# A change to a kernel

A Trainium2 kernel in Tile for eight cores. Each change is traced through the code before it is run; then its result is given, and at the end why.

## The inputs

From the reference program:

~~~python
D_MODEL = 1024
BATCH = 1
SEQ = 512
DEPTH = 1
DEC_BATCH = 1
DEC_SEQ = 1024
PAST_LEN = 128
GRID_W = 64
HEAD_DIM = 64
RMS_EPS = 1e-6
NEG_INF = -1e30
NA_HEADS = 8
NA_WIN_ROWS = 8
NA_WIN_COLS = 16
NA_COL_BLOCK = 16
NA_KEY_COLS = NA_COL_BLOCK + NA_WIN_COLS
DIFF_HEADS = 4
DIFF_Q_BLOCK = 128
DIL_PAIRS = ((128, 1), (512, 4), (2048, 16))
DIL_GROUPS = 3
DIL_HEADS = 4
DIL_Q_BLOCK = 64
A_W = NA_HEADS * HEAD_DIM
B_QK = DIFF_HEADS * 2 * HEAD_DIM
B_W = DIFF_HEADS * 2 * HEAD_DIM
C_QKV = DIL_GROUPS * DIL_HEADS * HEAD_DIM
C_W = DIL_HEADS * HEAD_DIM
N_BRANCH = 3
IN_SPLITS = (A_W, A_W, A_W, A_W, B_QK, B_QK, B_W, B_W, C_QKV, C_QKV, C_QKV, C_W, N_BRANCH * D_MODEL)
IN_WIDTH = 4 * A_W + 2 * B_QK + 2 * B_W + 3 * C_QKV + C_W + N_BRANCH * D_MODEL
kernel_name = 'hybrid_natten_diff_dilated_encoder'
_drawn_inputs = setup_float32
def setup_float32(seed: int = 0) -> dict:
    key = jax.random.key(0)
    ks = jax.random.split(key, 13)
    f32 = jnp.float32
    nrm = lambda k_, shape: jax.random.normal(k_, shape, dtype=f32)
    return {
        'x_prompt': nrm(ks[0], (BATCH, SEQ, D_MODEL)),
        'x_sample': nrm(ks[1], (DEC_BATCH, DEC_SEQ, D_MODEL)),
        'g_norm': 1.0 + 0.05 * nrm(ks[2], (DEPTH, D_MODEL)),
        'w_in': nrm(ks[3], (DEPTH, D_MODEL, IN_WIDTH)) * D_MODEL ** -0.5,
        'b_gate': 0.1 * nrm(ks[4], (DEPTH, N_BRANCH, D_MODEL)),
        'rpb': 0.1 * nrm(ks[5], (DEPTH, NA_HEADS, 2 * NA_WIN_ROWS - 1, 2 * NA_WIN_COLS - 1)),
        'lam_qk': 0.1 * nrm(ks[6], (DEPTH, 4, HEAD_DIM)),
        'g_diff': 1.0 + 0.05 * nrm(ks[7], (DEPTH, 2 * HEAD_DIM)),
        'w_br_a': nrm(ks[8], (DEPTH, A_W, D_MODEL)) * A_W ** -0.5,
        'w_br_b': nrm(ks[9], (DEPTH, B_W, D_MODEL)) * B_W ** -0.5,
        'w_br_c': nrm(ks[10], (DEPTH, C_W, D_MODEL)) * C_W ** -0.5,
        'w_out': nrm(ks[11], (DEPTH, D_MODEL, D_MODEL)) * D_MODEL ** -0.5,
        'g_final': 1.0 + 0.05 * nrm(ks[12], (D_MODEL,)),
    }
def setup_float32(seed=0):
    import zlib
    import numpy as np
    out = dict(_drawn_inputs(seed))
    spreads = {}
    factors = {'b_gate': 5.637, 'rpb': 8.0, 'g_diff': 4.317}
    for name, (base, spread) in spreads.items():
        noise = np.random.default_rng([zlib.crc32(name.encode()), seed]).standard_normal(out[name].shape)
        drawn = base * np.exp(spread * noise) if base else spread * noise
        out[name] = __import__('jax').numpy.asarray(drawn.astype(out[name].dtype))
    for name, factor in factors.items():
        out[name] = (out[name] * factor).astype(out[name].dtype)
    return out
def setup_inputs():
    return {k: jnp.asarray(v).astype(jnp.bfloat16) for k, v in setup_float32(0).items()}
~~~

## The kernel

This version passes the check below. Parts that the changes do not touch are left out, as marked.

~~~python
import numpy as np
import ml_dtypes
import concourse.bass as bass
from concourse import mybir
from concourse.libnrt import PhysicalAddress
from concourse.replica_groups import get_dma_mask_from_physical, logical_to_physical_core_id
BF = mybir.dt.bfloat16
F32 = mybir.dt.float32
F16 = mybir.dt.float16
AF = mybir.ActivationFunctionType
ALU = mybir.AluOpType
AX = mybir.AxisListType
GROUP = [list(range(8))]
NEG = -1e30
LAM_INIT = 0.2
EPS = 1e-6
def input_shard_spec():
    ax = ("core_a", "core_b", "hbm")
    return {"x_prompt": (None, ax, None), "x_sample": (None, ax, None)}
def _slopes(n):
    return 2.0 ** (-8.0 * np.arange(1, n + 1) / n)
def _table_b():
    out = np.zeros((8, 128, 1792), np.float16)
    a = np.arange(128)[:, None]
    f = np.arange(1792)[None, :]
    for c in range(8):
        out[c] = -_slopes(4)[c // 2] * np.abs(2 * a + (c % 2) - (f - 768))
    return out
# ... lines 29 to 43 left out
A_KINDS = ((0, 0, 8, 16), (0, 12, 0, 16), (8, 12, 4, 16))
A_NK = (256, 384, 384)
A_OFF = (0, 256, 640)
# ... lines 47 to 51 left out
        k0 = 4 if kind == 2 else 0
        nr = A_NK[kind] // 32
        for ci, (cb, ks) in enumerate(((0, 0), (1, 8), (3, 32))):
# ... lines 55 to 65 left out
def _sel_a():
    out = np.zeros((128, 8, 128), np.float32)
    for cb, ks in enumerate((0, 8, 24, 32)):
        for b2 in range(2):
            for rr in range(2):
                for j in range(32):
                    out[64 * rr + ks + j, cb * 2 + b2, 32 * (2 * b2 + rr) + j] = 1.0
    return out.astype(ml_dtypes.bfloat16)
C_QA, C_K0, C_KA, C_ZA, C_KB, C_QB, C_Q1, C_Q0, C_K1, C_K2, C_ZC, C_Q2, C_ZB, C_VB, C_V0, C_VA, C_V1, C_V2 = (
    0, 64, 128, 192, 256, 384, 512, 576, 640, 704, 768, 832, 896, 1024, 1152, 1216, 1280, 1344)
NW = 1408
def kernel(tc, ins, outs):
    nc = tc.nc
    spool = tc.sbuf_pool(name="const", bufs=1)
    wpool = tc.sbuf_pool(name="work", bufs=2)
    ppool = tc.psum_pool(name="ps", bufs=1)
    dpool = tc.tile_pool(name="dr", bufs=1, space=bass.MemoryType.DRAM)
    with spool as sp, wpool as wp, ppool as pp, dpool as dp:
        _body(tc, nc, ins, outs, sp, wp, pp, dp)
def _body(tc, nc, ins, outs, sp, wp, pp, dp):
    V, S, G, T, Y = nc.vector, nc.scalar, nc.gpsimd, nc.tensor, nc.sync
    load = {"v": 0.0, "s": 0.0}
    def evac(out, in_, n, scale=None, fast=False):
        cv = n * (0.6 if fast else 1.1) + 80
        cs = n * 0.87 + 110
        if load["v"] + cv <= load["s"] + cs:
            load["v"] += cv
            if scale is None:
                return V.tensor_copy(out, in_)
            return V.tensor_scalar_mul(out, in_, scale)
        load["s"] += cs
        if scale is None:
            return S.copy(out, in_)
        return S.activation(out, in_, AF.Copy, scale=scale)
    def mm_ps(shape, name, dt=F32):
        return pp.tile(shape, dt, name=name, tag="mm", bufs=2)
    with tc.block(schedule_with_timeline_sim=True):
        eps = sp.tile([128, 1], F32, name="eps")
        V.memset(eps[:], EPS)
        S.activation(eps[:], eps[:], AF.Square)
        xs = sp.tile([128, 1024], BF, name="xs", tag="xs")
        xp = sp.tile([64, 1024], BF, name="xp", tag="xp")
        Y.dma_start(out=xs[:], in_=ins["x_sample"][0])
        Y.dma_start(out=xp[:], in_=ins["x_prompt"][0])
        gn = sp.tile([128, 8], BF, name="gn")
        S.dma_start(out=gn[:], in_=ins["g_norm"][0].rearrange("(k p) -> p k", p=128))
        ident = sp.tile([128, 128], BF, name="ident")
        idt = nc.inline_tensor(np.eye(128, dtype=ml_dtypes.bfloat16), "idt")
        S.dma_start(out=ident[:], in_=idt[:, :])
        lq = sp.tile([128, 4, 64], BF, name="lq")
        S.dma_start(out=lq[:], in_=ins["lam_qk"][0:1].rearrange("o a b -> o (a b)").to_broadcast([128, 256]).rearrange("p (a b) -> p a b", a=4))
        gd = sp.tile([128, 1], BF, name="gd")
        S.dma_start(out=gd[:], in_=ins["g_diff"][0].rearrange("(p o) -> p o", o=1))
        bg = sp.tile([24, 128], BF, name="bg")
        S.dma_start(out=bg[:], in_=ins["b_gate"][0].rearrange("b (k p) -> (b k) p", p=128))
# ... lines 121 to 125 left out
        w1 = sp.tile([128, 8, 1024], BF, name="w1", tag="big3")
        w2 = sp.tile([128, 8, NW - 1024], BF, name="w2", tag="w2")
        def wc(k, col, n):
            return w1[:, k, col:col + n] if col < 1024 else w2[:, k, col - 1024:col - 1024 + n]
        def ldw(col, off, n, reg, mul):
            Y.dma_start(out=wc(slice(None), col, n), in_=win[:, :, bass.ds(reg * mul + off, n)])
        oc = lambda base, g: base + g * 256
        tabB = sp.tile([128, 1792], F16, name="tabB")
# ... lines 134 to 136 left out
        tabC = sp.tile([128, 1152], F32, name="tabC")
        tcc_ = nc.inline_tensor(_table_c(), "tabC_c")
        bias = sp.tile([128, 3, 1024], BF, name="biasA")
        selA = sp.tile([128, 8, 128], BF, name="selA", tag="selA")
        gfb = sp.tile([128, 1024], BF, name="gfb")
        mhalf = sp.tile([128, 1], F32, name="mhalf")
        V.memset(mhalf[:], -0.5)
        giS = sp.tile([128, 8, 128], BF, name="giS", tag="mTs")
        giP = sp.tile([128, 8, 64], BF, name="giP", tag="mTp")
        hS = sp.tile([128, 8, 1024], BF, name="hS", tag="big1")
        hP = sp.tile([128, 8, 512], BF, name="hP", tag="big2")
        id2 = sp.tile([128, 128], BF, name="id2")
        V.tensor_scalar_mul(id2[:], ident[:], 2.0)
        gnf = sp.tile([128, 8], F32, name="gnf")
        V.tensor_copy(gnf[:], gn[:])
        for (xt, n, gi) in ((xs, 128, giS), (xp, 64, giP)):
            ss = wp.tile([128, 1], F32, name="ss0")
            jk = wp.tile([128, 1024], BF, name="jk")
            if n == 64:
                S.activation(jk[0:n, :], xt[:], AF.Square, scale=1.0 / 32, accum_out=ss[0:n, :])
                V.tensor_scalar_add(ss[0:n, :], ss[0:n, :], EPS)
            else:
                V.tensor_tensor_reduce(out=jk[0:n, :], in0=xt[:], in1=xt[:], op0=ALU.mult, op1=ALU.add, scale=1.0 / 1024, scalar=EPS, accum_out=ss[0:n, :])
            rs = wp.tile([128, 1], F32, name="rs0")
            G.tensor_tensor(rs[0:n, :], ss[0:n, :], mhalf[0:n, :], op=ALU.pow)
            dg = wp.tile([128, 128], BF, name="dg")
            V.tensor_scalar_mul(dg[0:n, 0:n], ident[0:n, 0:n], rs[0:n, :])
            for kh in range(2):
                pt = pp.tile([128, 4, n], F32, name="pt0", tag="T", bufs=2)
                for k in range(4):
                    T.matmul(pt[:, k, :], xt[:, (4 * kh + k) * 128:(4 * kh + k + 1) * 128], dg[0:n, 0:n], start=True, stop=True)
                if kh == 0 or n == 64:
                    V.tensor_tensor(gi[:, 4 * kh:4 * kh + 4, :], pt[:], gnf[:, 4 * kh:4 * kh + 4].unsqueeze(2).to_broadcast([128, 4, n]), op=ALU.mult)
                else:
                    for k in range(4):
                        S.activation(gi[:, 4 + k, :], pt[:, k, :], AF.Copy, scale=gnf[:, 4 + k:5 + k])
        with tc.collective(replica_groups=GROUP, shared_outs=[hS[:], hP[:]], sems=3) as cc:
            for sem, ht, gi, ks in ((cc.sems[0], hS, giS, slice(0, 4)), (cc.sems[1], hS, giS, slice(4, 8)), (cc.sems[2], hP, giP, slice(0, 8))):
                inc = cc.remote_dma_broadcast_einops(ht[:, ks, :], gi[:, ks, :], remote_sem=sem, repeat="R p k t -> S p k (R t)")
                cc.wait_inc(sem, inc, acquire=[ht[:, ks, :]])
        warm = pp.tile([128, 512], F32, name="warm", tag="O", bufs=1)
        for _ in range(8):
            T.matmul(warm[:], giS[:, 0, :], giS[:, 0:4, :], start=True, stop=True)
        xrs = sp.tile([128, 1024], BF, name="xrs", tag="xs")
        xrp = sp.tile([128, 512], BF, name="xrp", tag="xp")
        for t in (selA[0:1, 0, 0:1], bias[0:1, 0, 0:1], gfb[0:1, 0:1], xrs[0:1, 0:1], xrs[64:65, 0:1], xrp[0:1, 0:1], xrp[32:33, 0:1], xrp[64:65, 0:1], xrp[96:97, 0:1]):
            G.tensor_copy(t, hS[0:1, 7, 0:1])
        V.tensor_copy(tabC[0:1, 0:1], hS[0:1, 0, 0:1])
        V.tensor_copy(tabB[0:1, 0:1], hS[0:1, 0, 0:1])
# ... lines 186 to 207 left out
        def tables_c():
            Y.dma_start(out=selA[:], in_=sA[:, :, :])
            Y.dma_start(out=bias[:], in_=mk[:, :, :])
        def tables():
            for r in range(8):
                G.dma_start(out=ub[r * 16:(r + 1) * 16, :, :], in_=band[:, :, 7 - r:23 - r, :].rearrange("p c a b -> p c (a b)"))
            for kind in range(3):
                n = A_NK[kind]
                o = 0 if kind == 2 else 128
                bv = bias[:, :, A_OFF[kind]:A_OFF[kind] + n]
                G.tensor_tensor(bv, bv, ub[:, :, o:o + n], op=ALU.add)
        ub = sp.tile([128, 3, 512], BF, name="ub", tag="recvs")
        sA = nc.inline_tensor(_sel_a(), "selA_c")
        band = sp.tile([16, 3, 23, 32], BF, name="band", tag="tg")
        def band_build():
            z = wp.tile([1, 640], BF, name="z640", bufs=1)
            V.memset(z[:], 0.0)
            rpd = dp.tile([1, 640], BF, name="rpd")
            S.dma_start(out=rpd[:], in_=z[:])
            flip = wp.tile([16, 16], BF, name="flip", bufs=1)
# ... lines 228 to 231 left out
            br = wp.tile([16, 15, 48], BF, name="br", bufs=1)
            S.dma_start(out=br[:], in_=bass.AP(tensor=rpd[:].tensor, offset=rpd[:].offset + 64 - 16, ap=[[1, 16], [31, 15], [1, 48]]))
            V.memset(band[:], 0.0)
            for lo, hi in ((0, 10), (10, 15)):
                pf = mm_ps([128, 480], "pfl")
                n = (hi - lo) * 48
                T.matmul(pf[0:16, 0:n], flip[:], br[:, lo:hi, :].rearrange("p a b -> p (a b)"), start=True, stop=True)
                pv = pf[0:16, 0:n].rearrange("p (a b) -> p a b", b=48)
                for ci in range(3):
                    V.tensor_copy(band[:, ci, 4 + lo:4 + hi, :], pv[:, :, 16 - 8 * ci:48 - 8 * ci])
        lprod = sp.tile([128, 2, 64], F32, name="lprod")
        lsum = sp.tile([128, 2], F32, name="lsum")
        V.tensor_tensor(lprod[:], lq[:, 0:4:2, :], lq[:, 1:4:2, :], op=ALU.mult)
        V.tensor_reduce(lsum[:], lprod[:], axis=AX.X, op=ALU.add)
        lexp = sp.tile([128, 2], F32, name="lexp")
        S.activation(lexp[:], lsum[:], AF.Exp)
        nlam = sp.tile([128, 1], F32, name="nlam")
        V.tensor_tensor(nlam[:], lexp[:, 1:2], lexp[:, 0:1], op=ALU.subtract)
        V.tensor_scalar_add(nlam[:], nlam[:], -LAM_INIT)
        gdf = sp.tile([128, 1], F32, name="gdf")
        V.tensor_scalar_mul(gdf[:], gd[:], 0.5 * (1.0 - LAM_INIT))
        bgf = sp.tile([128, 24], F32, name="bgf")
        pbg = pp.tile([128, 24], BF, name="pbg", tag="T", bufs=2)
        T.transpose(pbg[:], bg[:], ident[0:24, 0:24])
        V.tensor_scalar_mul(bgf[:], pbg[:], 0.5)
        sqk = sp.tile([128, 1], F32, name="sqk")
        V.memset(sqk[0:64, :], 0.125)
        V.memset(sqk[64:128, :], 1.0)
        class Seq:
            pass
        seqs = []
        for nm in ("s", "p"):
            q = Seq()
            q.nm = nm
            q.L = 1024 if nm == "s" else 512
            q.h = hS if nm == "s" else hP
            q.per = q.L // 8
            q.own = q.L // 2
# ... lines 270 to 272 left out
        def h_all(q, k, t0, n):
            return q.h[:, k, t0:t0 + n]
        def h_own(q, k, a0, n):
            return q.h[:].rearrange("p k (a two) -> p k a two", two=2)[:, k, a0:a0 + n, bass.ds(par, 1)]
        def silu(out, ps, n, p0, p1):
            th = wp.tile([128, 512], F32, name="th")
            S.activation(th[p0:p1, 0:n], ps, AF.Tanh, scale=0.5)
            V.scalar_tensor_tensor(out, th[p0:p1, 0:n], 1.0, ps, op0=ALU.add, op1=ALU.mult)
            load["v"] += n * 1.1 + 80
            load["s"] += n * 0.87 + 110
        def project(q):
            nm = q.nm
            L, own = q.L, q.own
            pack = sp.tile([128, 8 * L], BF, name="pack" + nm, tag="pack" + nm)
            pad = sp.tile([128, 4 * own], BF, name="pad" + nm)
            at = [0]
            def take(n):
                at[0] += n
                return pack[:, at[0] - n:at[0]]
            q.qak0, q.kb, q.zz = take(L), take(L), take(L)
            q.k12 = take(own)
            lo0 = at[0]
            q.qb1, q.q2p, q.q0p = take(own), take(own), take(own)
            q.zb = take(own)
            q.qb0, q.ka, q.q1p = pad[:, 0:own], pad[:, own:3 * own], pad[:, 3 * own:4 * own]
            for z in (pad[64:128, 0:own], pack[0:64, lo0:lo0 + own], pad[64:128, own:4 * own], pack[0:64, lo0 + own:lo0 + 3 * own]):
                G.tensor_copy(z[0:1, 0:1], giS[0:1, 7, 0:1])
                G.memset(z, 0.0)
            q.vb0 = take(2 * L).rearrange("p (b f) -> p b f", f=256)
            q.va = sp.tile([128, L], BF, name="va" + nm)[:].rearrange("p (g c f) -> p g c f", c=4, f=64)
            def t_all(col, fn):
                for t0 in range(0, q.L, 512):
                    ps = mm_ps([128, 512], "pj")
                    for k in range(8):
                        T.matmul(ps[:], wc(k, col, 128), h_all(q, k, t0, 512), start=(k == 0), stop=(k == 7))
                    fn(ps, t0, 512)
            def t_own(col, fn):
                n = q.own
                ps = mm_ps([128, 512], "pj")
                for k in range(8):
                    T.matmul(ps[:, 0:n], wc(k, col, 128), h_own(q, k, 0, n), start=(k == 0), stop=(k == 7))
                fn(ps, 0, n)
            def f_kaza(ps, t0, n):
                evac(q.ka[0:64, t0:t0 + n], ps[0:64, 0:n], n)
                silu(q.zz[64:128, t0:t0 + n], ps[64:128, 0:n], n, 64, 128)
            def f_zcq2(ps, t0, n):
                silu(q.zz[0:64, 0:n], ps[0:64, 0:n], n, 0, 64)
                evac(q.q2p[64:128, 0:n], ps[64:128, 0:n], n, 0.125)
            def f_qb(ps, t0, n):
                evac(q.qb0[0:64, 0:n], ps[0:64, 0:n], n, 0.125)
                evac(q.qb1[64:128, 0:n], ps[64:128, 0:n], n, 0.125)
            def f_q10(ps, t0, n):
                evac(q.q1p[0:64, 0:n], ps[0:64, 0:n], n, 0.125)
                evac(q.q0p[64:128, 0:n], ps[64:128, 0:n], n, 0.125)
            nb1 = q.own // 256
            q.nb1 = nb1
            q.v1 = sp.tile([128, 2 * nb1, 64], BF, name="v1" + nm)
            nu = q.own // 128
            q.nu = nu
            q.v2 = sp.tile([128, nu, 64], BF, name="v2" + nm)
            def proj_c12():
                t_own(C_K1, lambda ps, t0, n: evac(q.k12[:], ps[:, 0:n], n))
                t_own(C_ZC, f_zcq2)
                t_own(C_Q1, f_q10)
                vt = wp.tile([128, 512], BF, name="vt", tag="hn", bufs=2)
                t_own(C_V1, lambda ps, t0, n: evac(vt[:, 0:n], ps[:, 0:n], n))
                pt = pp.tile([128, 2 * nb1 + nu, 128], BF, name="ptv", tag="T", bufs=2)
                for c in range(2):
                    for b in range(nb1):
                        T.transpose(pt[:, c * nb1 + b, :], vt[:, 0:q.own].rearrange("p (m two) -> p m two", two=2)[:, b * 128:(b + 1) * 128, c], ident[:])
                for u in range(nu):
                    T.transpose(pt[:, 2 * nb1 + u, :], vt[:, 0:q.own].rearrange("p (n u) -> p n u", u=nu)[:, :, u], ident[:])
                evac(q.v1[:], pt[:, 0:2 * nb1, 0:64], 128 * nb1, fast=True)
                evac(q.v2[:], pt[:, 2 * nb1:, 64:128], 64 * nu, fast=True)
            def proj_qak0():
                t_all(C_QA, lambda ps, t0, n: evac(q.qak0[:].rearrange("p (b r c) -> p r b c", b=4, c=16)[:, t0 // 64:t0 // 64 + 8],
                                                   ps[:].rearrange("p (r b c) -> p r b c", b=4, c=16), n, sqk[:]))
            def proj_v():
                for b in range(q.L // 128):
                    ps = mm_ps([128, 256], "pv")
                    for k in range(8):
                        T.matmul(ps[:], h_all(q, k, b * 128, 128), wc(k, C_VB, 256), start=(k == 0), stop=(k == 7))
                    evac(q.vb0[:, b, :], ps[:], 256)
            def proj_qb():
                t_own(C_QB, f_qb)
                t_all(C_KB, lambda ps, t0, n: evac(q.kb[:, t0:t0 + n], ps[:, 0:n], n))
            def proj_zb():
                t_own(C_ZB, lambda ps, t0, n: silu(q.zb[:], ps[:, 0:n], n, 0, 128))
            def proj_a():
                t_all(C_KA, f_kaza)
                ng = q.rows // 4
                for cb in range(4):
                    ps = mm_ps([128, ng, 64], "pv")
                    for b2 in range(2):
                        T.matmul(ps[:], selA[:, cb * 2 + b2, :], q.vb0[:, b2::2, 192:256], start=(b2 == 0), stop=(b2 == 1))
                    evac(q.va[:, :, cb, :], ps[:], 64 * ng)
            q.proj_c12, q.proj_qak0, q.proj_v, q.proj_qb, q.proj_zb, q.proj_a = proj_c12, proj_qak0, proj_v, proj_qb, proj_zb, proj_a
        def softmax(ps, n, tab, m_out, l_out):
            s = wp.tile([128, 1024], F32, name="s", bufs=3)
            V.tensor_tensor_reduce(out=s[:, 0:n], in0=ps, in1=tab, op0=ALU.add, op1=ALU.max, scale=1.0, scalar=-3e38, accum_out=m_out)
            load["v"] += n * 1.05 + 130
            nmx = wp.tile([128, 1], F32, name="nmx", bufs=4)
            V.tensor_scalar_mul(nmx[:], m_out, -1.0)
            P = wp.tile([128, 1024], BF, name="P", bufs=3)
            S.activation(P[:, 0:n], s[:, 0:n], AF.Exp, bias=nmx[:], accum_out=l_out)
            load["s"] += n * 0.87 + 230
            return P
        def transp(P, n):
            nch = n // 128
            pt = pp.tile([128, 8, 128], BF, name="pt", tag="T", bufs=2)
            for j in range(nch):
                T.transpose(pt[:, j, :], P[:, j * 128:(j + 1) * 128], ident[:])
            PT = wp.tile([128, 8, 128], BF, name="PT", bufs=2)
            evac(PT[:, 0:nch, :], pt[:, 0:nch, :], n, fast=True)
            return PT
        def stages(q):
            q.hw = q.own // 8
            q.stage = sp.tile([128, 8, 3 * q.hw], BF, name="stage" + q.nm)
            q.recv = sp.tile([128, 8, 3 * q.hw], BF, name="recv" + q.nm, tag="recv" + q.nm)
            G.tensor_copy(q.stage[0:1, 0, 2 * q.hw:2 * q.hw + 1], giS[0:1, 7, 0:1])
            G.memset(q.stage[0:64, :, 2 * q.hw:3 * q.hw], 0.0)
        def unit(dst, ql, kr, n, tab, vs):
            ps = pp.tile([128, 512], F32, name="sc", tag="S", bufs=3)
            T.matmul(ps[:, 0:n], ql, kr, start=True, stop=True)
            P = softmax(ps[:, 0:n], n, tab, dst[:, 64:65], dst[:, 65:66])
            PT = transp(P, n)
            o = pp.tile([128, 64], F32, name="o", tag="O", bufs=1)
            for j in range(n // 128):
                T.matmul(o[:], PT[:, j, :], vs[j], start=(j == 0), stop=(j == n // 128 - 1))
            evac(dst[:, 0:64], o[:], 64)
        def attend_c12(q):
            nm = q.nm
            q.og = sp.tile([128, 3, q.nb, 66], F32, name="og" + nm)
            o1 = sp.tile([128, 2 * q.nb1, 66], F32, name="o1" + nm)
            o2 = sp.tile([128, q.nu, 66], F32, name="o2" + nm)
            for c in range(2):
                qv = q.q1p.rearrange("p (m two) -> p m two", two=2)[:, :, c]
                kv = q.k12.rearrange("p (m two) -> p m two", two=2)[:, :, c]
                n = q.own // 2
                for b in range(q.nb1):
                    c0 = 512 + 128 - 128 * b
                    unit(o1[:, c * q.nb1 + b, :], qv[:, b * 128:(b + 1) * 128], kv, n, tabC[:, c0:c0 + n],
                         [q.v1[:, c * q.nb1 + j, :] for j in range(q.nb1)])
            t2 = 896 if nm == "s" else 1024
            for u in range(q.nu):
                uv = lambda t: t.rearrange("p (n u) -> p n u", u=q.nu)[:, :, u]
                unit(o2[:, u, :], uv(q.q2p), uv(q.k12), 128, tabC[:, t2:t2 + 128], [q.v2[:, u, :]])
            d1 = dp.tile([q.own, 66], F32, name="d1" + nm)
            d2 = dp.tile([q.own, 66], F32, name="d2" + nm)
            for c in range(2):
                Y.dma_start(out=d1[:].rearrange("(b p two) f -> two p b f", two=2, p=128)[c], in_=o1[:, c * q.nb1:(c + 1) * q.nb1, :])
            Y.dma_start(out=d2[:].rearrange("(n u) f -> n u f", u=q.nu), in_=o2[:])
            Y.dma_start(out=q.og[:, 1, :, :], in_=d1[:].rearrange("(b p) f -> p b f", p=128))
            Y.dma_start(out=q.og[:, 2, :, :], in_=d2[:].rearrange("(b p) f -> p b f", p=128))
        def attend_c0(q):
            for i in range(q.nb):
                lo, hi = max(0, 256 * i - 128), min(q.L, 256 * i + 384)
                c0 = lo - (256 * i - 128)
                unit(q.og[:, 0, i, :], q.q0p[:, i * 128:(i + 1) * 128], q.qak0.rearrange("p (b r c) -> p r b c", b=4, c=16)[:, lo // 64:hi // 64], hi - lo, tabC[:, c0:c0 + hi - lo],
                     [q.vb0[:, j, 128:192] for j in range(lo // 128, hi // 128)])
        def merge_c(q):
            nm, nb, og = q.nm, q.nb, q.og
            M = wp.tile([128, 4], F32, name="cM")
            V.tensor_reduce(M[:, 0:nb], og[:, :, :, 64].rearrange("p g b -> p b g"), axis=AX.X, op=ALU.max)
            d = wp.tile([128, 3, 4], F32, name="cd")
            for g in range(3):
                V.tensor_tensor(d[:, g, 0:nb], og[:, g, :, 64], M[:, 0:nb], op=ALU.subtract)
            e = wp.tile([128, 3, 4], F32, name="ce")
            S.activation(e[:, :, 0:nb], d[:, :, 0:nb], AF.Exp)
            el = wp.tile([128, 3, 4], F32, name="cel")
            V.tensor_tensor(el[:, :, 0:nb], e[:, :, 0:nb], og[:, :, :, 65], op=ALU.mult)
            den = wp.tile([128, 4], F32, name="cden")
            V.tensor_reduce(den[:, 0:nb], el[:, :, 0:nb].rearrange("p g b -> p b g"), axis=AX.X, op=ALU.add)
            V.reciprocal(den[:, 0:nb], den[:, 0:nb])
            V.tensor_scalar_mul(den[:, 0:nb], den[:, 0:nb], 0.5)
            y = wp.tile([128, 4, 64], F32, name="cy")
            t = wp.tile([128, 4, 64], F32, name="ct")
            yb = sp.tile([128, nb, 128], BF, name="cyb" + nm)
            G.memset(yb[:, :, 64:128], 0.0)
            for g in range(3):
                V.tensor_tensor(e[:, g, 0:nb], e[:, g, 0:nb], den[:, 0:nb], op=ALU.mult)
                V.tensor_tensor((y if g == 0 else t)[:, 0:nb, :], og[:, g, :, 0:64], e[:, g, 0:nb].unsqueeze(2).to_broadcast([128, nb, 64]), op=ALU.mult)
                if g:
                    V.tensor_tensor((y if g == 1 else yb)[:, 0:nb, 0:64], y[:, 0:nb, :], t[:, 0:nb, :], op=ALU.add)
            load["v"] += 2500
            pt = pp.tile([128, 4, 128], BF, name="ptc", tag="T", bufs=2)
            for i in range(nb):
                T.transpose(pt[:, i, :], yb[:, i, :], ident[:])
            V.tensor_tensor(q.stage[0:64, :, q.hw:2 * q.hw], pt[0:64, 0:nb, :].rearrange("p b (s a) -> p (b s) a", a=q.hw),
                            q.zz[0:64, 0:q.own].rearrange("p (s a) -> p s a", a=q.hw), op=ALU.mult)
        yas = [sp.tile([128, 128], BF, name="ya%d" % i) for i in range(2)]
        yat = [0]
        for y in yas:
            G.memset(y[:, 0:64], 0.0)
        def attend_a(q):
            for kind, q0, k0 in (((1, 0, 0), (2, 8, 4)) if q.nm == "s" else ((0, 0, 0),)):
                n = A_NK[kind]
                nr = n // 32
                for cb in range(4):
                    ks = (0, 8, 24, 32)[cb]
                    ci = (0, 1, 1, 2)[cb]
                    ps = pp.tile([128, 512], F32, name="sc", tag="S", bufs=3)
                    ql = q.qak0[:, cb * q.rows * 16 + q0 * 16:cb * q.rows * 16 + q0 * 16 + 128]
                    kr = q.ka.rearrange("p (r c) -> p r c", c=64)[:, k0:k0 + nr, ks:ks + 32]
                    T.matmul(ps[:, 0:n], ql, kr, start=True, stop=True)
                    st = wp.tile([128, 4], F32, name="sta", bufs=4)
                    P = softmax(ps[:, 0:n], n, bias[:, ci, A_OFF[kind]:A_OFF[kind] + n], st[:, 0:1], st[:, 1:2])
                    PT = transp(P, n)
                    V.reciprocal(st[:, 2:3], st[:, 1:2])
                    V.tensor_scalar_mul(st[:, 2:3], st[:, 2:3], 0.5)
                    o = pp.tile([128, 64], F32, name="o", tag="O", bufs=1)
                    for j in range(n // 128):
                        T.matmul(o[:], PT[:, j, :], q.va[:, k0 // 4 + j, cb, :], start=(j == 0), stop=(j == n // 128 - 1))
                    y = yas[yat[0] % 2]
                    yat[0] += 1
                    evac(y[:, 64:128], o[:], 64, st[:, 2:3])
                    pt = pp.tile([128, 128], BF, name="pta", tag="T", bufs=2)
                    T.transpose(pt[:], y[:], ident[:])
                    zin = q.zz[64:128, :].rearrange("p (r c) -> p r c", c=64)[:, q0:q0 + 8, cb * 16:cb * 16 + 16]
                    hw = q.hw
                    if q.nm == "s":
                        dst = q.stage[64:128, q0 // 2:q0 // 2 + 4, hw:3 * hw].rearrange("p s (w c) -> p s w c", c=64)[:, :, :, cb * 16:cb * 16 + 16]
                        V.tensor_tensor(dst, pt[64:128, :].rearrange("p (s w c) -> p s w c", w=2, c=16), zin.rearrange("p (s w) c -> p s w c", w=2), op=ALU.mult)
                    else:
                        dst = q.stage[64:128, :, hw + cb * 16:hw + cb * 16 + 16]
                        V.tensor_tensor(dst, pt[64:128, :].rearrange("p (s c) -> p s c", c=16), zin, op=ALU.mult)
                    load["v"] += 500
        def attend_b(q, before_gate):
            L = q.L
            before_gate()
            for i in range(q.nb):
                st = wp.tile([128, 16], F32, name="stb", bufs=3)
                ss = []
                pss = {}
                for hf in range(L // 512):
                    for m in range(2):
                        ps = pp.tile([128, 512], F32, name="sc", tag="S", bufs=3)
                        pss[m, hf] = ps
                        T.matmul(ps[:], (q.qb0, q.qb1)[m][:, i * 128:(i + 1) * 128], q.kb[:, hf * 512:hf * 512 + 512], start=True, stop=True)
                        if hf == 0:
                            ss.append(wp.tile([128, 1024], F32, name="s", bufs=3))
                        f0 = 768 - 256 * i + hf * 512
                        V.tensor_tensor_reduce(out=ss[m][:, hf * 512:hf * 512 + 512], in0=ps[:], in1=tabB[:, f0:f0 + 512], op0=ALU.add, op1=ALU.max,
                                               scale=1.0, scalar=(-3e38 if hf == 0 else st[:, m:m + 1]), accum_out=st[:, m + 2 * hf:m + 2 * hf + 1])
                        load["v"] += 680
                mo = 2 * (L // 512 - 1)
                V.tensor_scalar_mul(st[:, 4:6], st[:, mo:mo + 2], -1.0)
                Ps = []
                for m in range(2):
                    P = wp.tile([128, 1024], BF, name="P", bufs=3)
                    S.activation(P[:, 0:L], ss[m][:, 0:L], AF.Exp, bias=st[:, 4 + m:5 + m], accum_out=st[:, 6 + m:7 + m])
                    load["s"] += L * 0.87 + 230
                    Ps.append(P)
                V.reciprocal(st[:, 8:10], st[:, 6:8])
                V.scalar_tensor_tensor(st[:, 10:11], st[:, 6:7], nlam[:], st[:, 9:10], op0=ALU.mult, op1=ALU.mult)
                W = wp.tile([128, 1024], BF, name="W", bufs=2)
                V.scalar_tensor_tensor(W[:, 0:L], Ps[1][:, 0:L], st[:, 10:11], Ps[0][:, 0:L], op0=ALU.mult, op1=ALU.add)
                load["v"] += L * 1.1 + 400
                PT = transp(W, L)
                o = pp.tile([128, 128], F32, name="ob", tag="O", bufs=1)
                for j in range(L // 128):
                    T.matmul(o[:], PT[:, j, :], q.vb0[:, j, 0:128], start=(j == 0), stop=(j == L // 128 - 1))
                sq = wp.tile([128, 128], F32, name="sq")
                V.tensor_scalar_mul(st[:, 14:15], st[:, 8:9], 128 ** -0.5)
                S.activation(sq[:], o[:], AF.Square, scale=st[:, 14:15], accum_out=st[:, 11:12])
                V.tensor_scalar_add(st[:, 12:13], st[:, 11:12], EPS)
                G.tensor_tensor(st[:, 12:13], st[:, 12:13], mhalf[:], op=ALU.pow)
                V.tensor_tensor(st[:, 13:14], st[:, 12:13], st[:, 8:9], op=ALU.mult)
                y = wp.tile([128, 128], BF, name="yb")
                evac(y[:], o[:], 128, st[:, 13:14])
                pt = pp.tile([128, 128], BF, name="ptb", tag="T", bufs=2)
                T.transpose(pt[:], y[:], ident[:])
                nd = 128 // q.hw
                V.scalar_tensor_tensor(q.stage[:, i * nd:(i + 1) * nd, 0:q.hw], pt[:].rearrange("p (s a) -> p s a", a=q.hw), gdf[:],
                                       q.zb[:, i * 128:(i + 1) * 128].rearrange("p (s a) -> p s a", a=q.hw), op0=ALU.mult, op1=ALU.mult)
        def exchange(q):
            with tc.collective(replica_groups=GROUP, shared_outs=[q.recv[:]], sems=1) as cc:
                (r,) = cc.sems
                inc = cc.remote_dma_broadcast_einops(q.recv[:], q.stage[:], remote_sem=r, rearrange="R p S f -> S p R f")
                cc.wait_inc(r, inc, acquire=[q.recv[:]])
            hw = q.hw
            q.a2 = sp.tile([128, 4, 2 * hw], BF, name="a2" + q.nm)
            q.c2 = sp.tile([128, 4, hw], BF, name="c2" + q.nm)
            for e in range(2):
                half = slice(64 * e, 64 * e + 64)
                Y.dma_start(out=q.a2[half, :, :], in_=q.recv[64:128, e::2, hw:3 * hw])
                Y.dma_start(out=q.c2[half, :, :], in_=q.recv[0:64, 4 * e:4 * e + 4, hw:2 * hw])
        gall = sp.tile([128, 8, 192], BF, name="gall")
        tg = sp.tile([128, 24, 192], BF, name="tg", tag="tg")
        def gates():
            V.tensor_copy(gall[:, :, 0:128].rearrange("p k (two a) -> p k a two", two=2), giS[:].rearrange("p k (a two) -> p k a two", two=2))
            V.tensor_copy(gall[:, :, 128:192].rearrange("p k (two a) -> p k a two", two=2), giP[:].rearrange("p k (a two) -> p k a two", two=2))
            wgx = sp.tile([128, 4, 8, 256], BF, name="wgx", tag="big1")
            for c in range(24):
                ps = mm_ps([128, 192], "pg")
                if c % 2 == 0:
                    if 6 <= c < 14:
                        wg = wgx[:, c // 2 - 3]
                    else:
                        wg = wp.tile([128, 8, 256], BF, name="wg", bufs=3)
                    if c < 6:
                        G.tensor_copy(wg[0:1, 0, 0:1], qs.kb[0:1, 0:1])
                    Y.dma_start(out=wg[:], in_=win[:, :, 6656 + c * 128:6656 + c * 128 + 256])
                for k in range(8):
                    T.matmul(ps[:], wg[:, k, (c % 2) * 128:(c % 2) * 128 + 128], gall[:, k, :], start=(k == 0), stop=(k == 7))
                S.activation(tg[:, c, :], ps[:], AF.Tanh, bias=bgf[:, c:c + 1], scale=0.5)
        def branches(q, wa, wb):
            hw = q.hw
            n = 2 * hw
            g0 = 0 if q.nm == "s" else 128
            per = 4
            mT = q.mT = sp.tile([128, 8, n], BF, name="mT" + q.nm, tag="mT" + q.nm)
            for grp in range(8 // per):
                pa = pp.tile([128, per, n], F32, name="pa", tag="S", bufs=3)
                pc = pp.tile([128, per, n], F32, name="pc", tag="S", bufs=3)
                pb = pp.tile([128, per, n], F32, name="pb", tag="S", bufs=3)
                for jj in range(per):
                    d = (grp * per + jj) * 128
                    for r in range(4):
                        T.matmul(pa[:, jj, :], wa[:, r, d:d + 128], q.a2[:, r, :].rearrange("p (a two) -> p two a", two=2), start=(r == 0), stop=(r == 3))
                    for r in range(2):
                        T.matmul(pc[:, jj, :], wa[:, 4 + r, d:d + 128], q.c2[:, 2 * r:2 * r + 2, :], start=(r == 0), stop=(r == 1))
                for jj in range(per):
                    d = (grp * per + jj) * 128
                    for h in range(4):
                        T.matmul(pb[:, jj, :], wb[:, h, d:d + 128], q.recv[:, 2 * h:2 * h + 2, 0:hw], start=(h == 0), stop=(h == 3))
                ms = []
                for bi, pz in enumerate((pa, pb, pc)):
                    mt = wp.tile([128, per, n], BF, name="mg%d" % bi)
                    V.scalar_tensor_tensor(mt[:], tg[:, bi * 8 + grp * per:bi * 8 + grp * per + per, g0:g0 + n], 1.0, pz[:], op0=ALU.add, op1=ALU.mult)
                    ms.append(mt)
                V.tensor_tensor(ms[0][:], ms[0][:], ms[1][:], op=ALU.add)
                V.tensor_tensor(mT[:, grp * per:(grp + 1) * per, :], ms[0][:], ms[2][:], op=ALU.add)
        def output(q, wo, gfb, gfp, xrs, xrp):
            n = 2 * q.hw
            mT = q.mT
            ssf = wp.tile([128, 4], F32, name="ssf")
            jk = wp.tile([128, 1024], BF, name="jk")
            xg = wp.tile([128, 512], F32, name="th")
            cs = (slice(0, 512), slice(512, 1024))
            def square(hf, ps):
                S.activation(jk[0:n, cs[hf]], ps, AF.Square, scale=1.0 / 32, accum_out=ssf[0:n, hf:hf + 1])
            def rstd():
                V.scalar_tensor_tensor(ssf[0:n, 2:3], ssf[0:n, 0:1], 4 * EPS, ssf[0:n, 1:2], op0=ALU.add, op1=ALU.add)
                G.tensor_tensor(ssf[0:n, 3:4], ssf[0:n, 2:3], mhalf[0:n, :], op=ALU.pow)
            if q.nm == "s":
                fo = sp.tile([128, 1024], BF, name="fos", tag="selA")
                for hf in range(2):
                    ps = mm_ps([128, 512], "pw")
                    T.matmul(ps[:], id2[:], xrs[:, cs[hf]], start=True, stop=False)
                    for k in range(8):
                        T.matmul(ps[:], mT[:, k, :], wo[:, k, cs[hf]], start=False, stop=(k == 7))
                    square(hf, ps[:])
                    if hf == 0:
                        V.tensor_tensor(xg[:], ps[:], gfb[:, cs[0]], op=ALU.mult)
                rstd()
                S.activation(fo[:, cs[0]], xg[:], AF.Copy, scale=ssf[:, 3:4])
                V.scalar_tensor_tensor(fo[:, cs[1]], ps[:], ssf[:, 3:4], gfb[:, cs[1]], op0=ALU.mult, op1=ALU.mult)
            else:
                fo = sp.tile([128, 512], BF, name="fop", tag="recvs")
                pw = mm_ps([128, 512], "pw")
                pz = [pw[64 * hf:64 * hf + 64, :] for hf in range(2)]
                for hf in range(2):
                    T.matmul(pz[hf], id2[:, 64 * hf:64 * hf + 64], xrp[:], start=True, stop=False)
                for k in range(8):
                    for hf in range(2):
                        T.matmul(pz[hf], mT[:, k, :], wo[:, k, cs[hf]], start=False, stop=(k == 7))
                S.activation(jk[:, cs[0]], pw[:], AF.Square, scale=1.0 / 32, accum_out=ssf[:, 0:1])
                for hf in range(2):
                    V.tensor_copy(ssf[64 * hf:64 * hf + 64, 1:2], ssf[64 - 64 * hf:128 - 64 * hf, 0:1])
                V.scalar_tensor_tensor(ssf[:, 2:3], ssf[:, 0:1], 4 * EPS, ssf[:, 1:2], op0=ALU.add, op1=ALU.add)
                G.tensor_tensor(ssf[:, 3:4], ssf[:, 2:3], mhalf[:], op=ALU.pow)
                V.tensor_tensor(xg[:, 0:256], pw[:, 256:512], gfp[:, 256:512], op=ALU.mult)
                V.scalar_tensor_tensor(fo[:, 0:256], pw[:, 0:256], ssf[:, 3:4], gfp[:, 0:256], op0=ALU.mult, op1=ALU.mult)
                S.activation(fo[:, 256:512], xg[:, 0:256], AF.Copy, scale=ssf[:, 3:4])
            return fo
        def deliver():
            quarters = [slice(256 * c, 256 * c + 256) for c in range(4)]
            evs = sp.tile([128, 8, 1024], BF, name="evs", tag="big1")
            evp = sp.tile([128, 8, 512], BF, name="evp", tag="packp")
            with tc.collective(replica_groups=GROUP, shared_outs=[evs[:], evp[:]], sems=6) as cc:
                for q in (qs, qp):
                    fo = fos if q is qs else output(q, *big[2:])
                    if q is qs:
                        parts = [(lambda r, c=c: evs[:, r, c], fo[:, c], sem) for c, sem in zip(quarters, cc.sems)]
                    else:
                        parts = [(lambda r, h=h: evp[h, r, :], fo[h, :], sem) for h, sem in ((slice(0, 64), cc.sems[4]), (slice(64, 128), cc.sems[5]))]
                    for arm in tc.SwitchCoreId([mybir.EngineType.Pool]):
                        rank = arm.logical % 8
                        phys = [logical_to_physical_core_id(arm.logical - rank + c, arm.node_id_4) for c in range(8)]
                        to = PhysicalAddress.from_phys(phys[0], node_id=arm.node_id_4)
                        masks = [get_dma_mask_from_physical(p, phys[0]) for p in phys]
                        arrive = sum(bin(m).count("1") for m in masks[1:])
                        for ev, src, sem in parts:
                            if rank:
                                cc.remote_dma(ev(rank), src, remote_sem=sem, pid=to.pnc, routing_id=to.rid, dma_engine_mask=masks[rank])
                        if rank == 0:
                            if q is qs:
                                cc.wait_entry_barrier(synchronizes=[])
                            for ev, src, sem in parts:
                                cc.wait_inc(sem, arrive, acquire=[ev(slice(1, 8))])
                    S.copy((evs if q is qs else evp)[:, 0, :], fo[:])
                    with tc.If(pid == 0):
                        if q is qs:
                            out = outs[1][0].rearrange("(r a two) d -> two a r d", r=8, two=2)
                            for c in quarters:
                                for two in range(2):
                                    Y.dma_start(out=out[two][:, :, c], in_=evs[two * 64:(two + 1) * 64, :, c])
                        else:
                            out = outs[0][0].rearrange("(r a two) (hf d) -> hf two a r d", r=8, two=2, hf=2)
                            for hf in range(2):
                                for two in range(2):
                                    o = 64 * hf + two * 32
                                    Y.dma_start(out=out[hf, two], in_=evp[o:o + 32, :, :])
        def big_weights():
            wa = sp.tile([128, 6, 1024], BF, name="wa", tag="big3")
            Y.dma_start(out=wa[:, 0:4, :], in_=ins["w_br_a"][0].rearrange("(k p) c -> p k c", p=128))
            for e in range(2):
                Y.dma_start(out=wa[64 * e:64 * e + 64, 4:6, :], in_=ins["w_br_c"][0, 128 * e:128 * e + 128, :].rearrange("(k p) c -> p k c", p=64))
            wb = sp.tile([128, 4, 1024], BF, name="wb", tag="big2")
            Y.dma_start(out=wb[:], in_=ins["w_br_b"][0].rearrange("(k p) c -> p k c", p=128))
            wo = sp.tile([128, 8, 1024], BF, name="wo", tag="packs")
            V.tensor_copy(wo[0:1, 0, 0:1], tg[0:1, 6, 0:1])
            Y.dma_start(out=wo[:], in_=ins["w_out"][0].rearrange("(k p) c -> p k c", p=128))
            Y.dma_start(out=gfb[:], in_=ins["g_final"].rearrange("(o d) -> o d", o=1).to_broadcast([128, 1024]))
            gfp = sp.tile([128, 512], BF, name="gfp", tag="w2")
            for hf in range(2):
                Y.dma_start(out=gfp[64 * hf:64 * hf + 64, :], in_=ins["g_final"][hf * 512:hf * 512 + 512].rearrange("(o d) -> o d", o=1).to_broadcast([64, 512]))
            src = ins["x_sample"][0].rearrange("(a two) d -> two a d", two=2)
            for two in range(2):
                Y.dma_start(out=xrs[two * 64:two * 64 + 64, :], in_=src[two])
            src = ins["x_prompt"][0].rearrange("(a two) (hf d) -> hf two a d", two=2, hf=2)
            for hf in range(2):
                for two in range(2):
                    Y.dma_start(out=xrp[64 * hf + two * 32:64 * hf + two * 32 + 32, :], in_=src[hf, two])
            return wa, wb, wo, gfb, gfp, xrs, xrp
        qs, qp = seqs
        stages(qs)
        stages(qp)
        project(qs)
        project(qp)
        qs.proj_qb()
        tables_c()
        band_build()
        tables()
        qs.proj_v()
        attend_b(qs, qs.proj_zb)
        qs.proj_c12()
        attend_c12(qs)
        qs.proj_qak0()
        attend_c0(qs)
        qs.proj_a()
        attend_a(qs)
        qp.proj_qb()
        qp.proj_v()
        merge_c(qs)
        exchange(qs)
        qp.proj_c12()
        attend_c12(qp)
        attend_b(qp, qp.proj_zb)
        qp.proj_qak0()
        qp.proj_a()
        attend_a(qp)
        attend_c0(qp)
        merge_c(qp)
        exchange(qp)
        gates()
        big = big_weights()
        branches(qs, *big[0:2])
        fos = output(qs, *big[2:])
        branches(qp, *big[0:2])
    deliver()
~~~

## The check

Each version is built for the chip and then run in the instruction-level simulator with its race detector on. The run must end, and the outputs must be finite and agree with the reference within bounds. A version can fail by a data race, a semaphore race, a deadlock, NaN or inf, wrong values, a read of memory that it has not written, or a refusal by the build. The simulator fills memory that was never written with NaN and refuses most reads of bytes that still belong to an earlier tile. Tile gives a tile its slot at its first write; tiles of one tag take their slots in the order in which the code first writes them, while other ready work may be reordered; a deadlock over slots is found when the kernel is built. The race detector takes semaphore waits and drains, with what follows from them, as order. Queue order serves between TensorE's matmuls and transposes, except in the row-tile case below; on another engine it does not order a compute instruction's write after an earlier compute instruction's read, whatever the distance. It also counts as data races, when nothing orders them, two engines on one PSUM bank and 32-partition quadrant, reads included; two matmuls from different row tiles of one tiling mode into one bank and quadrant; and two Pool instructions in which different Q7 cores both read or both write the same 16 partitions, the cores being counted from each operand's start partition. A wait on an engine's compute instruction covers its earlier compute instructions. Most reads of SBUF or PSUM bytes last written under another tensor's name are refused, padding included.

## Change 1, to the kernel above

~~~diff
--- before.py
+++ after.py
@@ -174,9 +174,9 @@
             for sem, ht, gi, ks in ((cc.sems[0], hS, giS, slice(0, 4)), (cc.sems[1], hS, giS, slice(4, 8)), (cc.sems[2], hP, giP, slice(0, 8))):
                 inc = cc.remote_dma_broadcast_einops(ht[:, ks, :], gi[:, ks, :], remote_sem=sem, repeat="R p k t -> S p k (R t)")
                 cc.wait_inc(sem, inc, acquire=[ht[:, ks, :]])
-        warm = pp.tile([128, 512], F32, name="warm", tag="O", bufs=1)
+        obank = pp.tile([128, 4, 128], F32, name="obank", tag="O", bufs=1)
         for _ in range(8):
-            T.matmul(warm[:], giS[:, 0, :], giS[:, 0:4, :], start=True, stop=True)
+            T.matmul(obank[:].rearrange("p a b -> p (a b)"), giS[:, 0, :], giS[:, 0:4, :], start=True, stop=True)
         xrs = sp.tile([128, 1024], BF, name="xrs", tag="xs")
         xrp = sp.tile([128, 512], BF, name="xrp", tag="xp")
         for t in (selA[0:1, 0, 0:1], bias[0:1, 0, 0:1], gfb[0:1, 0:1], xrs[0:1, 0:1], xrs[64:65, 0:1], xrp[0:1, 0:1], xrp[32:33, 0:1], xrp[64:65, 0:1], xrp[96:97, 0:1]):
@@ -257,6 +257,17 @@
         sqk = sp.tile([128, 1], F32, name="sqk")
         V.memset(sqk[0:64, :], 0.125)
         V.memset(sqk[64:128, :], 1.0)
+        ring = {"o": 0, "t": 0}
+        def o_slot(w):
+            ring["o"] += 1
+            return obank[:, ring["o"] % 4, 0:w]
+        tbank = [pp.tile([128, 8, 128], BF, name="tbank%d" % i, tag="T", bufs=2) for i in range(2)]
+        def t_slot(n):
+            if n > 4:
+                ring["t"] += ring["t"] % 2
+            at = ring["t"] % 4
+            ring["t"] += 2 if n > 4 else 1
+            return tbank[at // 2][:, 4 * (at % 2):4 * (at % 2) + n, :]
         class Seq:
             pass
         seqs = []
@@ -336,7 +347,7 @@
                 t_own(C_Q1, f_q10)
                 vt = wp.tile([128, 512], BF, name="vt", tag="hn", bufs=2)
                 t_own(C_V1, lambda ps, t0, n: evac(vt[:, 0:n], ps[:, 0:n], n))
-                pt = pp.tile([128, 2 * nb1 + nu, 128], BF, name="ptv", tag="T", bufs=2)
+                pt = t_slot(2 * nb1 + nu)
                 for c in range(2):
                     for b in range(nb1):
                         T.transpose(pt[:, c * nb1 + b, :], vt[:, 0:q.own].rearrange("p (m two) -> p m two", two=2)[:, b * 128:(b + 1) * 128, c], ident[:])
@@ -379,7 +390,7 @@
             return P
         def transp(P, n):
             nch = n // 128
-            pt = pp.tile([128, 8, 128], BF, name="pt", tag="T", bufs=2)
+            pt = t_slot(nch)
             for j in range(nch):
                 T.transpose(pt[:, j, :], P[:, j * 128:(j + 1) * 128], ident[:])
             PT = wp.tile([128, 8, 128], BF, name="PT", bufs=2)
@@ -396,10 +407,10 @@
             T.matmul(ps[:, 0:n], ql, kr, start=True, stop=True)
             P = softmax(ps[:, 0:n], n, tab, dst[:, 64:65], dst[:, 65:66])
             PT = transp(P, n)
-            o = pp.tile([128, 64], F32, name="o", tag="O", bufs=1)
+            o = o_slot(64)
             for j in range(n // 128):
-                T.matmul(o[:], PT[:, j, :], vs[j], start=(j == 0), stop=(j == n // 128 - 1))
-            evac(dst[:, 0:64], o[:], 64)
+                T.matmul(o, PT[:, j, :], vs[j], start=(j == 0), stop=(j == n // 128 - 1))
+            evac(dst[:, 0:64], o, 64)
         def attend_c12(q):
             nm = q.nm
             q.og = sp.tile([128, 3, q.nb, 66], F32, name="og" + nm)
@@ -455,7 +466,7 @@
                 if g:
                     V.tensor_tensor((y if g == 1 else yb)[:, 0:nb, 0:64], y[:, 0:nb, :], t[:, 0:nb, :], op=ALU.add)
             load["v"] += 2500
-            pt = pp.tile([128, 4, 128], BF, name="ptc", tag="T", bufs=2)
+            pt = t_slot(4)
             for i in range(nb):
                 T.transpose(pt[:, i, :], yb[:, i, :], ident[:])
             V.tensor_tensor(q.stage[0:64, :, q.hw:2 * q.hw], pt[0:64, 0:nb, :].rearrange("p b (s a) -> p (b s) a", a=q.hw),
@@ -480,22 +491,22 @@
                     PT = transp(P, n)
                     V.reciprocal(st[:, 2:3], st[:, 1:2])
                     V.tensor_scalar_mul(st[:, 2:3], st[:, 2:3], 0.5)
-                    o = pp.tile([128, 64], F32, name="o", tag="O", bufs=1)
+                    o = o_slot(64)
                     for j in range(n // 128):
-                        T.matmul(o[:], PT[:, j, :], q.va[:, k0 // 4 + j, cb, :], start=(j == 0), stop=(j == n // 128 - 1))
+                        T.matmul(o, PT[:, j, :], q.va[:, k0 // 4 + j, cb, :], start=(j == 0), stop=(j == n // 128 - 1))
                     y = yas[yat[0] % 2]
                     yat[0] += 1
-                    evac(y[:, 64:128], o[:], 64, st[:, 2:3])
-                    pt = pp.tile([128, 128], BF, name="pta", tag="T", bufs=2)
-                    T.transpose(pt[:], y[:], ident[:])
+                    evac(y[:, 64:128], o, 64, st[:, 2:3])
+                    pt = t_slot(1)[:, 0, :]
+                    T.transpose(pt, y[:], ident[:])
                     zin = q.zz[64:128, :].rearrange("p (r c) -> p r c", c=64)[:, q0:q0 + 8, cb * 16:cb * 16 + 16]
                     hw = q.hw
                     if q.nm == "s":
                         dst = q.stage[64:128, q0 // 2:q0 // 2 + 4, hw:3 * hw].rearrange("p s (w c) -> p s w c", c=64)[:, :, :, cb * 16:cb * 16 + 16]
-                        V.tensor_tensor(dst, pt[64:128, :].rearrange("p (s w c) -> p s w c", w=2, c=16), zin.rearrange("p (s w) c -> p s w c", w=2), op=ALU.mult)
+                        V.tensor_tensor(dst, pt[64:128].rearrange("p (s w c) -> p s w c", w=2, c=16), zin.rearrange("p (s w) c -> p s w c", w=2), op=ALU.mult)
                     else:
                         dst = q.stage[64:128, :, hw + cb * 16:hw + cb * 16 + 16]
-                        V.tensor_tensor(dst, pt[64:128, :].rearrange("p (s c) -> p s c", c=16), zin, op=ALU.mult)
+                        V.tensor_tensor(dst, pt[64:128].rearrange("p (s c) -> p s c", c=16), zin, op=ALU.mult)
                     load["v"] += 500
         def attend_b(q, before_gate):
             L = q.L
@@ -529,21 +540,21 @@
                 V.scalar_tensor_tensor(W[:, 0:L], Ps[1][:, 0:L], st[:, 10:11], Ps[0][:, 0:L], op0=ALU.mult, op1=ALU.add)
                 load["v"] += L * 1.1 + 400
                 PT = transp(W, L)
-                o = pp.tile([128, 128], F32, name="ob", tag="O", bufs=1)
+                o = o_slot(128)
                 for j in range(L // 128):
-                    T.matmul(o[:], PT[:, j, :], q.vb0[:, j, 0:128], start=(j == 0), stop=(j == L // 128 - 1))
+                    T.matmul(o, PT[:, j, :], q.vb0[:, j, 0:128], start=(j == 0), stop=(j == L // 128 - 1))
                 sq = wp.tile([128, 128], F32, name="sq")
                 V.tensor_scalar_mul(st[:, 14:15], st[:, 8:9], 128 ** -0.5)
-                S.activation(sq[:], o[:], AF.Square, scale=st[:, 14:15], accum_out=st[:, 11:12])
+                S.activation(sq[:], o, AF.Square, scale=st[:, 14:15], accum_out=st[:, 11:12])
                 V.tensor_scalar_add(st[:, 12:13], st[:, 11:12], EPS)
                 G.tensor_tensor(st[:, 12:13], st[:, 12:13], mhalf[:], op=ALU.pow)
                 V.tensor_tensor(st[:, 13:14], st[:, 12:13], st[:, 8:9], op=ALU.mult)
                 y = wp.tile([128, 128], BF, name="yb")
-                evac(y[:], o[:], 128, st[:, 13:14])
-                pt = pp.tile([128, 128], BF, name="ptb", tag="T", bufs=2)
-                T.transpose(pt[:], y[:], ident[:])
+                evac(y[:], o, 128, st[:, 13:14])
+                pt = t_slot(1)[:, 0, :]
+                T.transpose(pt, y[:], ident[:])
                 nd = 128 // q.hw
-                V.scalar_tensor_tensor(q.stage[:, i * nd:(i + 1) * nd, 0:q.hw], pt[:].rearrange("p (s a) -> p s a", a=q.hw), gdf[:],
+                V.scalar_tensor_tensor(q.stage[:, i * nd:(i + 1) * nd, 0:q.hw], pt.rearrange("p (s a) -> p s a", a=q.hw), gdf[:],
                                        q.zb[:, i * 128:(i + 1) * 128].rearrange("p (s a) -> p s a", a=q.hw), op0=ALU.mult, op1=ALU.mult)
         def exchange(q):
             with tc.collective(replica_groups=GROUP, shared_outs=[q.recv[:]], sems=1) as cc:
@@ -732,13 +743,13 @@
         attend_b(qp, qp.proj_zb)
         qp.proj_qak0()
         qp.proj_a()
-        attend_a(qp)
         attend_c0(qp)
-        merge_c(qp)
-        exchange(qp)
         gates()
         big = big_weights()
         branches(qs, *big[0:2])
         fos = output(qs, *big[2:])
+        attend_a(qp)
+        merge_c(qp)
+        exchange(qp)
         branches(qp, *big[0:2])
     deliver()
~~~

### Trace

1. The hunks, in order.
   - `warm` becomes `obank` [128,4,128] F32, tag "O", bufs=1, written by the same eight matmuls.
   - `o_slot(w)` hands out columns of `obank`. `tbank` (two [128,8,128] BF tiles, tag "T", bufs=2) and `t_slot(n)` hand out halves or wholes of them.
   - `proj_c12` takes `ptv` from `t_slot(2 * nb1 + nu)`.
   - `transp` takes `pt` from `t_slot(nch)`.
   - `unit` takes `o` from `o_slot(64)`.
   - `merge_c` takes `ptc` from `t_slot(4)`.
   - `attend_a` and `attend_b` take `o` and their last `pt` from the rings.
   - In the main order, `attend_a(qp)`, `merge_c(qp)` and `exchange(qp)` move behind `output(qs)`.

2. Sizes. `obank` is 4*128*4 = 2048 bytes, one bank. Each `tbank` is 8*128*2 = 2048 bytes, one bank. The tags still take mm 2, T 2, S 3 and O 1, which is eight banks. The warm matmul covers 512 fp32 columns, within one bank as before.

3. Does `t_slot` ever run past its tile? In `attend_b(qs)`, L=1024.
   - The first `transp` asks for 8: t=0, at=0, `tbank[0][:, 0:8]`, and t becomes 2.
   - The last transpose asks for 1: at=2, `tbank[1][:, 0:1]`, and t becomes 3.
   - The next 8: t is odd, so it becomes 4, at=0, `tbank[0]` whole, and t becomes 6.
   - The following 1 gives at=2 again.

   Every n>4 request starts at an even index, so its offset is 0. Requests of at most 4 sit at 0 or 4 and end at 8 at the latest. Request sizes are 8 for `proj_c12` of s (nb1=2, nu=4) and 4 for p (nb1=1, nu=2). `attend_c12` gives 1 or 2, `attend_c0` 2 to 4, `attend_a` 2 or 3, and `attend_b(qp)` 4. In the p case `pt[:, 2*nb1:, 64:128]` cuts a view already limited to 4, so it yields 2 entries, matching `v2`. No overrun.

4. Does `o_slot` fit? The index is 1, 2, 3, 0 and so on, with width 64 or 128 in 128 columns. It fits.

5. All four O slots share one bank and quadrants. Could TensorE fill slot 2 while ScalarE or VectorE drains slot 1? That would be a PSUM bank conflict. The slots are views of a single tensor, and Tile serialises a same-bank pair of two engines within a tensor even where the bytes differ. So `T.matmul(o, ...)` of the next unit waits for `evac(dst[:, 0:64], o, 64)` of the previous one. The intended four-deep ring behaves like the old bufs=1, slow but ordered. In `attend_b`, `S.activation(sq[:], o, ...)` and `evac(y[:], o, ...)` read one slot, and a VectorE evacuation is kept apart from the ScalarE read by the same rule.

6. Accumulation bits are the sharper question. The Trainium skill's PSUM page says that a `first_mm` clears the bits of the whole 2 KiB bank over its quadrants, so a second group started before the first ends would turn later adds into overwrites. Can the groups of two units interleave?
   - Unit A's matmuls (j = 0..n/128-1, start at j=0) precede A's evacuation by a true dependency.
   - Unit B's first matmul follows that evacuation by the same-bank dependency of step 5.
   - B's start therefore comes after A's last add.

   In `attend_b(qs)` all eight adds of `PT[:, j, :]` finish before the Square, and the next o group begins after both readers. The bits cleared in idle slots matter to no open group, since clearing leaves data alone. The bit hazard does not arise.

7. The same for `tbank`. Its writers are bf16 transposes, which the PSUM page says never accumulate, so cleared bits are harmless. A half read by one engine while TensorE writes the other half is a same-tensor, same-bank pair and is serialised. Two readers of different halves on VectorE and ScalarE are likewise separated. Each run is 128 bf16 elements starting on a multiple of 256 bytes, so the transpose's paired words are aligned.

8. Slot order for tag "T". Code order of first writes is the four `pt0` tiles, `pbg`, `tbank0` (first `transp`), `tbank1` (first one-wide transpose). `pbg`'s only reader is `V.tensor_scalar_mul(bgf[:], pbg[:], 0.5)`, ahead of them. Every later "T" user (`ptv`, `pt`, `ptc`, `pta`, `ptb`) now uses the two banks, so no third tile waits for a slot that is never released. For "O", `o` and `ob` were both converted, so `obank` is the sole tile.

   The narrower row tiles of `pt0` (64 rows) and `pbg` (24 rows) end in VectorE or ScalarE reads before the bank passes on, which orders the 128-row transposes behind them.

9. Written before read. Each consumer reads only what was transposed: `PT[:, 0:nch, :]` from `pt[:, 0:nch, :]`, and `merge_c(qp)` reads `0:nb` = 2 of 4. `attend_a` reads `pt[64:128]` of a full transpose. Views such as `pt.rearrange` act on access patterns, as `q.ka.rearrange` does. VectorE still has one PSUM input per instruction.

10. The reorder: does a tag's next tile land on data that `attend_a(qp)` or `merge_c(qp)` needs?
    - They read packp (`qak0`, `zz`), `padp`, `vap`, `bias`, `yas` and `ogp`, and write `stagep`.
    - Before them now come `tg` (over band), `wgx` (big1, over hS), `wa` (big3, over w1), `wb` (big2, over hP), `wo` (packs), `gfp` (w2), `mTs` (over giS) and `fos` (over selA).
    - hP, w1, w2 and selA are last read by `qp.proj_a()` or earlier, still ahead. giS is last read in `gates`.
    - packp's successor `evp` is in `deliver`.

    `wo` needs the last qs pack readers; `gates` reads `qs.kb` before it. None of these is a late reader of a displaced tile.

11. Could the new order deadlock? `branches(qs)` takes three "S" tiles per group and frees them through the `mt` operations. It needs `a2`, `c2` and recvs from `exchange(qs)`, already ahead on every core, and `tg` from `gates`. `attend_a(qp)` then takes "S" tiles after it. `output(qs)` holds two "mm" tiles, and none of the moved calls uses "mm". Work tiles are not carried across the move. All dependencies point backwards in the code.

12. Exchanges. `exchange(qs)`, `exchange(qp)`, `deliver` keep their order on every core. `branches(qp)` still follows `exchange(qp)`, and `stagep` is filled by `attend_b(qp)`, `attend_a(qp)` and `merge_c(qp)` before it. `deliver` opens its own collective with its own six semaphores. The readiness of `evs` rests on wgx's release and that of `evp` on packp's, tracked as tiles. How a sender waits for readiness lies inside the collective helper and is not altered here.

13. Engine choice by `evac` depends on `load`, whose running totals change with the new order. Both branches are legal for every operand, and `scale=st[:, 2:3]` works on either engine.

14. Weighing. The riskiest access is the next unit's `start=True` into `obank` while another slot's sum is live; the same-bank, same-tensor ordering between the matmuls and `evac(dst[:, 0:64], o, 64)` closes it. Second is the moved exchange close to `deliver`, where no new dependency cycle appears. The forecast is a pass, with some doubt left for the builder's ordering of groups within one bank.

Verdict before the run: it passes the check (chance of passing: 77 in 100).

### Result

The version passed the check.

## Why change 1 passed

A near version deadlocked:

~~~text
concourse.bass_interp.DeadlockException: Deadlock detected!
Tile wa_1755 (needed by I-1756, InstDMACopy from kernel.py::700) is waiting for a slot of tag 'big3' of pool 'const' (bufs=1); all of that tag's slots are held by w1_127.
Tile wb_1759 (needed by I-1760, InstDMACopy from kernel.py::704) is waiting for a slot of tag 'big2' of pool 'const' (bufs=1); all of that tag's slots are held by hP_141.
Tile pj_1908 (needed by I-1909, InstMatmult from kernel.py::324) is waiting for a slot of tag 'mm' of pool 'ps' (bufs=2); all of that tag's slots are held by pw_1881, pw_1893.
If the tiles on a line above must be live at the same time, raise bufs= for their tag or give some of them another tag.
[cut]
~~~

From that version to this one:

~~~diff
--- before.py
+++ after.py
@@ -740,14 +740,14 @@
         exchange(qs)
         qp.proj_c12()
+        attend_c12(qp)
+        attend_b(qp, qp.proj_zb)
         qp.proj_qak0()
         qp.proj_a()
-        attend_c12(qp)
-        attend_a(qp)
+        attend_c0(qp)
         gates()
         big = big_weights()
         branches(qs, *big[0:2])
         fos = output(qs, *big[2:])
-        attend_b(qp, qp.proj_zb)
-        attend_c0(qp)
+        attend_a(qp)
         merge_c(qp)
         exchange(qp)
~~~

The easiest place to break was the call order at the end. `big_weights()` writes `wa` under tag "big3", held by `w1`, and `wb` under "big2", held by `hP`; each tag has a single slot in the pool `const`. Neither write can start until every reader of `w1` and `hP` has run, so no such reader may itself wait on what follows from `wa` or `wb`.

One reader is hidden: `attend_b(qp, qp.proj_zb)` runs `before_gate()`, so `proj_zb` multiplies `wc(k, C_ZB, 128)` (column 896, in `w1`) by `h_own` from `hP` into an "mm" tile. In the near version that call followed `output(qs)`. The message then closes a ring: `wa` waits for `w1`, `wb` for `hP`, and `pj` waits for "mm", held by two `pw` tiles. The two `pw` tiles come before that `pj` in code order and take their slots with the `xrs` matmuls; their remaining matmuls read `mT`, which `branches(qs)` builds from `wa` and `wb`.

Here `attend_b(qp, qp.proj_zb)`, `qp.proj_qak0()` and `qp.proj_a()` all stand before `big_weights()`. The calls of the p sequence moved behind it, `attend_a(qp)`, `merge_c(qp)` and `exchange(qp)`, read neither `w1` nor `hP` and take no "mm" tile. The rule comes from the message and the check's text: a tag's next tile waits for a slot.

In `obank`, Tile's ordering of two engines on one bank of a tensor, with each unit's true dependencies, keeps a new `start=True` behind the previous evacuation.

The trace in hindsight. The forecast was right. Steps 10 and 11 decided it: `hP`, `w1`, `w2` and `selA` are last read by `qp.proj_a()` or earlier, and none of the moved calls uses "mm". The trace did not name `proj_zb` inside `attend_b` as the hidden reader, but "or earlier" covers it.

Step 3 has a false count: "`attend_c0` 2 to 4". The spans are 384 or 512 for s and 384 for p, so the requests are 3 or 4; the no-overrun finding stands.

Step 12 left the sender's readiness inside the collective helper, unseen. The pass settles, in the simulator, that the moved exchange and the order of groups in one bank are accepted; it settles nothing about the chip.

To carry over. When calls are moved across a point where new tiles take over single-slot tags, list every reader of the displaced tiles, including projections passed in as callbacks, and check that each precedes the takeover and holds no slot in a ring with it.
